# A change to a kernel

A Trainium2 kernel in raw Bass. Each change is traced through the code before it is run; then its result is given, and at the end why.

## The inputs

From the reference program:

~~~python
D_MODEL = 1024
BATCH = 1
SEQ = 512
DEPTH = 2
HEAD_DIM = 64
D_CONV = 512
D_LRU = 512
N_CONV_GROUPS = D_CONV // HEAD_DIM
N_LRU_HEADS = D_LRU // HEAD_DIM
D_MIX = D_CONV + D_LRU
D_IN = 3 * D_CONV + 2 * D_LRU
CONV_A_WIDTH = 3
CONV_B_WIDTH = 4
LRU_C = 8.0
D_FF = 3072
N_EXPERTS = 8
TOP_K = 2
D_FF_EXPERT = 3584
MOE_BLOCK = 128
N_DENSE = (DEPTH + 1) // 2
N_MOE = DEPTH // 2
EPS = 1e-6
kernel_name = "hymba_conv_rglru_moe_trunk"
_drawn_inputs = setup_inputs
def setup_inputs(seed: int = 0) -> dict:
    key = jax.random.key(seed)
    ks = jax.random.split(key, 24)
    f32 = jnp.float32
    def nrm(k, shape, fan_in):
        return jax.random.normal(k, shape, f32) * (fan_in ** -0.5)
    def gain(k, shape):
        return 1.0 + 0.05 * jax.random.normal(k, shape, f32)
    def small(k, shape):
        return 0.02 * jax.random.normal(k, shape, f32)
    u = jax.random.uniform(ks[10], (DEPTH, D_LRU), f32, 0.9, 0.999)
    s_root = u ** (1.0 / LRU_C)
    lam = jnp.log(s_root) - jnp.log1p(-s_root)
    return {
        "x": jax.random.normal(ks[0], (BATCH, SEQ, D_MODEL), f32),
        "norm_mix_g": gain(ks[1], (DEPTH, D_MODEL)),
        "w_in": nrm(ks[2], (DEPTH, D_MODEL, D_IN), D_MODEL),
        "conv_a_w": nrm(ks[3], (DEPTH, CONV_A_WIDTH, D_CONV), CONV_A_WIDTH),
        "conv_a_b": small(ks[4], (DEPTH, D_CONV)),
        "conv_b_w": nrm(ks[5], (DEPTH, CONV_B_WIDTH, D_LRU), CONV_B_WIDTH),
        "conv_b_b": small(ks[6], (DEPTH, D_LRU)),
        "lru_w_r": nrm(ks[7], (DEPTH, N_LRU_HEADS, HEAD_DIM, HEAD_DIM), HEAD_DIM),
        "lru_b_r": small(ks[8], (DEPTH, D_LRU)),
        "lru_w_i": nrm(ks[9], (DEPTH, N_LRU_HEADS, HEAD_DIM, HEAD_DIM), HEAD_DIM),
        "lru_b_i": small(ks[11], (DEPTH, D_LRU)),
        "lru_lambda": lam,
        "mix_out_g": gain(ks[12], (DEPTH, D_MIX)),
        "w_out": nrm(ks[13], (DEPTH, D_MIX, D_MODEL), D_MIX),
        "norm_ffn_g": gain(ks[14], (DEPTH, D_MODEL)),
        "ffn_w1": nrm(ks[15], (N_DENSE, D_MODEL, D_FF), D_MODEL),
        "ffn_w3": nrm(ks[16], (N_DENSE, D_MODEL, D_FF), D_MODEL),
        "ffn_w2": nrm(ks[17], (N_DENSE, D_FF, D_MODEL), D_FF),
        "router_w": nrm(ks[18], (N_MOE, D_MODEL, N_EXPERTS), D_MODEL),
        "expert_w1": nrm(ks[19], (N_MOE, N_EXPERTS, D_MODEL, D_FF_EXPERT), D_MODEL),
        "expert_w3": nrm(ks[20], (N_MOE, N_EXPERTS, D_MODEL, D_FF_EXPERT), D_MODEL),
        "expert_w2": nrm(ks[21], (N_MOE, N_EXPERTS, D_FF_EXPERT, D_MODEL), D_FF_EXPERT),
        "final_g": gain(ks[22], (D_MODEL,)),
    }
def setup_inputs(seed=0):
    import zlib
    import numpy as np
    out = dict(_drawn_inputs(seed))
    spreads = {}
    factors = {'lru_b_r': 4.31, 'lru_b_i': 5.647}
    for name, (base, spread) in spreads.items():
        noise = np.random.default_rng([zlib.crc32(name.encode()), seed]).standard_normal(out[name].shape)
        drawn = base * np.exp(spread * noise) if base else spread * noise
        out[name] = __import__('jax').numpy.asarray(drawn.astype(out[name].dtype))
    for name, factor in factors.items():
        out[name] = (out[name] * factor).astype(out[name].dtype)
    return out
~~~

## The kernel

This version passes the check below. Parts that the changes do not touch are left out, as marked.

~~~python
from contextlib import ExitStack
import concourse.bass as bass
from concourse import mybir
P = 128
F32 = mybir.dt.float32
F32R = mybir.dt.float32r
U32 = mybir.dt.uint32
I32 = mybir.dt.int32
ALU = mybir.AluOpType
ACT = mybir.ActivationFunctionType
AX = mybir.AxisListType.X
D = 1024
T = 512
KD = D // P
TB = T // P
# ... lines 16 to 18 left out
E = 8
EPS = 1e-6
RAW, CONV = 3, 6
UNIT = 2048
MIX_UNITS = 14
SECTIONS = (3, 4, 2, 0, 1)
OUT_ORDER = (0, 2, 3, 1)
FFN_G, MOE_G = 3072 // 256, 3584 // 256
# ... lines 27 to 32 stand in the diff
LEAD = 5
MORE = (2 * T - 1) // WIN
DEEP = (T - 1) // WIN
VIS = E + MORE + 1
# ... lines 37 to 39 left out
MOE_BASE = MIX1_BASE + MIX_UNITS
# ... lines 41 to 46 left out
def build_program(nc, x, norm_mix_g, w_in, conv_a_w, conv_a_b, conv_b_w, conv_b_b, lru_w_r, lru_b_r,
                  lru_w_i, lru_b_i, lru_lambda, mix_out_g, w_out, norm_ffn_g, ffn_w1, ffn_w3, ffn_w2,
                  router_w, expert_w1, expert_w3, expert_w2, final_g, out):
    with ExitStack() as ctx:
# ... lines 51 to 55 left out
        whi = sb("whi", [P, CONV, UNIT], F32R)
        wlo = sb("wlo", [P, CONV, UNIT], F32R)
        XN = sb("XN", [P, 2, KD, T], F32R)
        RES = sb("RES", [P, TB, D], F32)
        OV = sb("OV", [P, 8192], F32)
        hid = sb("hid", [P, 2, 2 * HALF], F32R)
        ident = sb("ident", [P, P], F32)
        tri = sb("tri", [P, P], F32)
        ones = sb("ones", [P, P], F32)
# ... lines 65 to 74 left out
        idx = sb("idx", [P, 2], U32)
        sizes = sb("sizes", [1, E], I32)
        table = sb("table", [1, 8], I32)
        PS = ctx.enter_context(nc.psum_tensor("PS", [P, 8, 512], F32))
# ... lines 79 to 90 left out
        XF = XN.rearrange("p a k n -> p (a k n)")
        XX = XF[:, 0:2 * KD * WIN].rearrange("p (a k n) -> p a k n", a=2, k=KD)
# ... lines 93 to 96 left out
        yt = OV[:, 4608:6656].rearrange("p (b n) -> p b n", b=2)
        c1c = OV[:, 0:2048].rearrange("p (b n) -> p b n", b=2)
        sA, hM = (OV[:, GROUP * i:GROUP * i + GROUP] for i in range(2))
# ... lines 100 to 105 stand in the diff
        m1, i1, m2, i2, gd, zero8 = (vec[:, a:b] for a, b in ((0, 4), (4, 8), (8, 12), (12, 16), (16, 20), (24, 32)))
        extra, cum, cumx, cbase = (rt[12][:, 8 * i:8 * i + 8] for i in range(4))
        pre = OV[:, 6848:6888]
        pos = OV[:, 6912:6952]
        lamw = OV[:, 6656:6784]
        LT = OV[:, 5632:6144]
        S0 = OV[:, 4608:4608 + TB * WIN].rearrange("p (b n) -> p b n", b=TB)
        slots, tokf = OV[:, 5376:5376 + WIN], OV[:, 5568:5568 + TB]
        praw = OV[:, 6784:6848].rearrange("p (k e) -> p k e", k=KD)
        e_T = PS[:, 2:4, :].rearrange("p a (k n) -> p (a k) n", n=P)
# ... lines 116 to 122 stand in the diff
          yout_done sq_done stat_done rt_done yn_done yhi_done ylo_done wout_done res_done
          w1_done w3_done w2_done c1_done s1_done sl_done c3_done s3_done hm_done hh_done hl_done
          hid_zero unit_used up_half a_free h_done T_ready hid_hi hid_ok w1_low w1_sum w1_silu w3_low w3_sum
          y_part y_evac gath_in gT_done ghi_done glo_done y_stored
          log_done log_sb log_T first_sel first_list gd_ok gate_exp sel_ok pos_done addr_ok list_zero zero_out list_out lists_in idx_ok turns sizes_ok table_ok
          fin0 fin1 fin2 fin3 fin_acc fin_ready out_done""".split()
# ... lines 129 to 163 left out
        def mix_gate(eng, l, i):
            if i >= CONV:
                eng.wait_ge(s["z_done"], 10 * l + i - CONV + 1)
            elif l > 0:
                for n in ("w1_done", "w3_done", "w2_done"):
                    eng.wait_ge(s[n], MOE_F)
        def group_gate(eng, part, f, df):
            eng.wait_ge(s[("w1_done", "w3_done", "w2_done")[part]], df + (f - 2))
        def unit_free(eng, du, n):
            eng.wait_ge(s["unit_used"], du + (n + 1))
# ... lines 174 to 184 stand in the diff
            with eng.Fori(0, MORE) as j:
                with eng.If(j < n_more):
                    visit(j + E, *args)
                with eng.Else():
                    eng.nop()
        block = ctx.enter_context(nc.Block())
        @block.sync
        def _(sp):
# ... lines 193 to 198 left out
            for b in range(TB):
                sp.dma_start(RES[:, b, :], x[0, b * P:(b + 1) * P, :]).then_inc(s[f"x{b}"], 16)
                if b == 1:
                    sp.dma_start(gB, norm_mix_g[0].partition_broadcast(P)).then_inc(s["gB0_in"], 16)
            def mixer_units(l):
                for i in range(10):
                    if l == 0 and i == 2:
                        for v, c in rows:
                            sp.dma_start(prow[c:c + v.shape[0], :], v).then_inc(s["prm_in"], 16)
                        sp.dma_start(praw, router_w[0].rearrange("(k p) e -> p k e", p=P)).then_inc(s["rw_in"], 16)
# ... lines 209 to 259 left out
        def _(act):
            act.wait_ge(s["small_ok"], 3)
# ... lines 262 to 264 left out
            act.sem_inc(s["a_free"], 1)
            def split(u0, du, q, halves=(0, 1)):
                r = u0 % RAW
                for h in halves:
                    act.wait_ge(s[f"raw{r}{h}"], q * 16 + 16 * (u0 // RAW + 1))
                    act.activation(whi[:, u0 % CONV, half(h)], raw[:, r, half(h)],
                                   ACT.Copy).then_inc(s["hi_done"], 1)
# ... lines 272 to 420 left out
            def x_split(i):
                act.wait_ge(s["gT_done"], i * 2 + 1)
                for b in range(2):
                    act.activation(XX[:, 0, 4 * b:4 * b + 4, 0:P], PS[:, b, :].rearrange("p (k n) -> p k n", n=P),
                                   ACT.Copy).then_inc(s["ghi_done"], 1)
            def x_split_ext(i):
                act.wait_ge(s["gT_done"], i * 2 + 2)
                act.activation(XX[:, 0, :, P:WIN], e_T[:, :, 0:EXT], ACT.Copy).then_inc(s["ghi_done"], 1)
# ... lines 429 to 433 left out
            def silu(i, g, n):
                act.wait_ge(s["unit_used"], i * UNITS + g * 6 + (CONV + n))
                act.wait_ge(s["h_done"], i * GROUPS + g + 1)
                act.activation(sA, PS[:, 0, :], ACT.Silu).then_inc(s["a_free"], 1)
            def hidden_hi(i, g, bk):
                act.wait_ge(s["T_ready"], i * GROUPS + g + 1)
                act.activation(hidH, PS[:, bk, :], ACT.Copy).then_inc(s["hid_hi"], 1)
            def low_columns(i, g, u, part):
                for p in range(2):
                    if p == 0:
                        act.wait_ge(s["up_half"], i * (2 * GROUPS) + g * 2 + (part + 1))
                    else:
                        act.wait_ge(s["unit_used"], i * UNITS + g * 6 + (CONV + u))
                    act.activation(low[:, pair(p), :], PS[:, pair(p), WIN:2 * WIN],
                                   ACT.Copy).then_inc(s[("w1_low", "w3_low")[part]], 1)
# ... lines 449 to 452 left out
            def heavy_hi(i, g, used):
                act.wait_ge(s["h_done"], i * GROUPS + g + 2)
                act.wait_ge(s["unit_used"], i * UNITS + g * 6 + (CONV + used))
                act.activation(hidH3, hv[:, :, 0:P], ACT.Copy)
                act.activation(hidE3[:, :, 0:EXT], hv[:, :, P:WIN], ACT.Copy).then_inc(s["hid_hi"], 1)
            def light(i):
                silu(i, 0, 2)
                m_split(i, 0, 5, 6, 7, 8)
                hidden_hi(i, 0, 1)
                with act.Fori(1, GROUPS - 1) as g:
                    silu(i, g, 0)
                    m_split(i, g, 3, 4, 5, 6)
                    hidden_hi(i, g, 2)
                    m_split(i, g, 7, 8)
                g = GROUPS - 1
                silu(i, g, 0)
                m_split(i, g, 3, 4, 5, 6)
                hidden_hi(i, g, 2)
                for n in ("w1_low", "w1_silu", "w3_low"):
                    act.sem_inc(s[n], 2 * GROUPS)
            def heavy(i):
                m_split(i, 0, 5, 6)
                low_columns(i, 0, 2, 0)
                heavy_silu(i, 0)
                m_split(i, 0, 7, 8)
                low_columns(i, 0, 4, 1)
                heavy_hi(i, 0, 0)
                with act.Fori(1, GROUPS - 1) as g:
                    m_split(i, g, 3, 4)
                    low_columns(i, g, 0, 0)
                    heavy_silu(i, g)
                    m_split(i, g, 5, 6)
                    low_columns(i, g, 2, 1)
                    m_split(i, g, 7, 8)
                    heavy_hi(i, g, 4)
                g = GROUPS - 1
                m_split(i, g, 3, 4)
                low_columns(i, g, 0, 0)
                heavy_silu(i, g)
                m_split(i, g, 5, 6)
# ... lines 493 to 499 stand in the diff
                    light(i)
                x_split(i + 1)
                x_split_ext(i + 1)
                m_split(i, GROUPS - 1, 7, 8, 9, 10)
                act.wait_ge(s["unit_used"], i * UNITS + (CONV + UNITS))
                act.wait_ge(s["y_stored"], i * 32 + 16)
                if ext:
                    act.activation(yt[0:EXT, 1, :].rearrange("p (a n) -> p a n", a=2), PS[64:64 + EXT, 6:8, :],
                                   ACT.Copy).then_inc(s["y_part"], 1)
                else:
                    act.sem_inc(s["y_part"], 1)
                act.activation(yt[:, 0, :].rearrange("p (a n) -> p a n", a=2), PS[:, 4:6, :],
                               ACT.Copy).then_inc(s["y_evac"], 1)
            for l in range(LAYERS):
# ... lines 514 to 523 left out
                if l == 0:
                    act.wait_ge(s["rw_in"], 16)
                    act.activation(RW[:, :, 0:E], praw, ACT.Copy).then_inc(s["rw_hi"], 1)
# ... lines 527 to 532 left out
                if l:
                    act.wait_ge(s["wout_done"], 2 * TB)
                    for a, b in ((0, TB - 1), (TB - 1, TB)):
                        act.wait_ge(s["log_done"], b)
                        act.activation(LT[0:E, a * P:b * P], PS[0:E, a // 3, a * P:b * P], ACT.Copy).then_inc(s["log_sb"], 1)
                    for i in range(2, LEAD):
                        split(nxt + i, 0, 0)
                if l == 0:
# ... lines 541 to 544 left out
                    for b in range(2):
                        act.wait_ge(s["y_evac"], b + 1)
# ... lines 547 to 553 left out
            x_split(0)
            x_split_ext(0)
            for t in range(4):
# ... lines 557 to 563 stand in the diff
        @block.vector
        def _(dve):
            for n in ("s1_done", "s3_done", "hm_done", "hl_done"):
                dve.sem_inc(s[n], F0)
            for n in ("h_done", "hid_ok"):
                dve.sem_inc(s[n], 1)
            steps = [0]
            def step(ins):
                steps[0] += 1
                ins.then_inc(s["step"], 1)
                dve.wait_ge(s["step"], steps[0])
            def split(u0, du, halves=(0, 1)):
                w = u0 % CONV
                for h in halves:
                    dve.wait_ge(s["hi_done"], du * 2 + (2 * u0 + h + 1))
                    dve.tensor_tensor(wlo[:, w, half(h)], raw[:, u0 % RAW, half(h)], whi[:, w, half(h)].bitcast(F32),
                                      ALU.subtract).then_inc(s["lo_done"], 1)
# ... lines 581 to 587 left out
            def x_lo(n):
                b = n % TB
                if n == 4 * TB - 1:
                    for h in range(2):
                        if h:
                            dve.wait_ge(s["xhi_done"], n + 1)
                        else:
                            dve.wait_ge(s["last_hi"], 1)
                        o = slice(4 * h, 4 * h + 4), slice(b * P, (b + 1) * P)
                        dve.tensor_tensor(XN[:, 1, o[0], o[1]], PS[:, 6 + h, :].rearrange("p (k n) -> p k n", n=P),
                                          XN[:, 0, o[0], o[1]].bitcast(F32),
                                          ALU.subtract).then_inc(s["xlo_done" if h else "last_lo"], 1)
# ... lines 600 to 609 left out
            def start_norm():
                mean(0)
                dve.wait_ge(s["gB0_in"], 16)
# ... lines 613 to 630 left out
            def last_block():
                b, n = TB - 1, 4 * TB - 1
                for h in range(2):
# ... lines 634 to 636 left out
                    else:
                        dve.wait_ge(s["last_wout"], 1)
                    dve.tensor_tensor(RES[:, b, c], RES[:, b, c], PS[:, 2 + h, :],
                                      ALU.add).then_inc(s["res_done" if h else "last_add"], 1)
# ... lines 641 to 794 left out
            def x_split(i):
                for b in range(2):
                    dve.wait_ge(s["ghi_done"], i * 3 + (b + 1))
                    k = slice(4 * b, 4 * b + 4)
                    dve.tensor_tensor(XX[:, 1, k, 0:P], PS[:, b, :].rearrange("p (k n) -> p k n", n=P),
                                      XX[:, 0, k, 0:P].bitcast(F32), ALU.subtract).then_inc(s["glo_done"], 1)
            def x_split_ext(i):
                dve.wait_ge(s["ghi_done"], i * 3 + 3)
                dve.tensor_tensor(XX[:, 1, :, P:WIN], e_T[:, :, 0:EXT], XX[:, 0, :, P:WIN].bitcast(F32),
                                  ALU.subtract).then_inc(s["glo_done"], 1)
# ... lines 805 to 809 left out
            def gated(i, g, n):
                t = i * GROUPS + g
                dve.wait_ge(s["unit_used"], i * UNITS + g * 6 + (CONV + n))
                dve.wait_ge(s["a_free"], t + 2)
                dve.tensor_tensor(hM, PS[:, 2, :], sA, ALU.mult).then_inc(s["h_done"], 1)
            def hidden_lo(i, g, bk):
                dve.wait_ge(s["hid_hi"], i * GROUPS + g + 1)
                dve.tensor_tensor(hidL, PS[:, bk, :], hidH.bitcast(F32), ALU.subtract).then_inc(s["hid_ok"], 1)
            def heavy_sum(i, g, part):
                for p in range(2):
                    dve.wait_ge(s[("w1_low", "w3_low")[part]], i * (2 * GROUPS) + g * 2 + (p + 1))
                    dve.tensor_tensor((up1, hv)[part][:, pair(p), :], PS[:, pair(p), 0:WIN], low[:, pair(p), :],
                                      ALU.add).then_inc(s[("w1_sum", "w3_sum")[part]], 1)
# ... lines 823 to 826 left out
            def heavy_lo(i, g):
                dve.wait_ge(s["hid_hi"], i * GROUPS + g + 1)
                dve.tensor_tensor(hidL3, hv[:, :, 0:P], hidH3.bitcast(F32), ALU.subtract)
                dve.tensor_tensor(hidE3[:, :, 64:64 + EXT], hv[:, :, P:WIN], hidE3[:, :, 0:EXT].bitcast(F32),
                                  ALU.subtract).then_inc(s["hid_ok"], 1)
            def light(i):
                m_split(i, 0, 5, 6)
                gated(i, 0, 4)
                m_split(i, 0, 7, 8)
                hidden_lo(i, 0, 1)
                with dve.Fori(1, GROUPS - 1) as g:
                    m_split(i, g, 3, 4)
                    gated(i, g, 2)
                    m_split(i, g, 5, 6)
                    hidden_lo(i, g, 2)
                    m_split(i, g, 7, 8)
                g = GROUPS - 1
                m_split(i, g, 3, 4)
                gated(i, g, 2)
                m_split(i, g, 5, 6)
                hidden_lo(i, g, 2)
                for n in ("w1_sum", "w3_sum"):
                    dve.sem_inc(s[n], 2 * GROUPS)
            def heavy(i):
                m_split(i, 0, 5, 6)
                heavy_sum(i, 0, 0)
                m_split(i, 0, 7, 8)
                heavy_sum(i, 0, 1)
                heavy_lo(i, 0)
                with dve.Fori(1, GROUPS - 1) as g:
                    m_split(i, g, 3, 4)
                    heavy_sum(i, g, 0)
                    m_split(i, g, 5, 6)
                    heavy_sum(i, g, 1)
                    m_split(i, g, 7, 8)
                    heavy_lo(i, g)
                g = GROUPS - 1
                m_split(i, g, 3, 4)
                heavy_sum(i, g, 0)
# ... lines 866 to 872 stand in the diff
                    light(i)
                x_split(i + 1)
                x_split_ext(i + 1)
                m_split(i, GROUPS - 1, 7, 8, 9, 10)
                dve.wait_ge(s["y_part"], i + 1)
                if ext:
                    dve.tensor_tensor(yt[0:EXT, 1, :].rearrange("p (a n) -> p a n", a=2), PS[0:EXT, 6:8, :],
                                      yt[0:EXT, 1, :].rearrange("p (a n) -> p a n", a=2),
                                      ALU.add).then_inc(s["y_evac"], 1)
                else:
                    dve.sem_inc(s["y_evac"], 1)
# ... lines 884 to 899 left out
            for l in range(LAYERS):
# ... lines 901 to 916 left out
                if l == 0:
                    for h in range(2):
                        with dve.Fori(0, FFN_G // 2 - h) as g:
                            hidden(FFN_BASE + 3 + h * 3 * FFN_G, g * 6, F0 + h * 2 * FFN_G, g * 4, HALF)
                        if h:
                            mean(2 * TB)
                            mean(2 * TB + 1)
                            dve.wait_ge(s["gB_in"], 32)
# ... lines 925 to 931 left out
                        for c in range(2):
                            r = RES[:, 2 * h + c, :].rearrange("p (a n) -> p a n", a=2)
                            dve.tensor_tensor(r, r, PS[:, 4 + 2 * c:6 + 2 * c, :],
                                              ALU.add).then_inc(s["y_evac"], 1)
            def each(v):
                return v.unsqueeze(2).broadcast_to([P, TB, E])
            def every(v):
                return v.unsqueeze(1).broadcast_to([P, TB, E])
            L = PS[:, 2, 0:TB * E].rearrange("p (b e) -> p b e", b=TB)
            eq, k1, L2, k2 = r3[2], r3[3], r3[4], r3[5]
            dve.wait_ge(s["log_T"], 1)
            dve.wait_ge(s["const_ok"], 4)
            def pick(v, m, i, mask):
                step(dve.tensor_reduce(m, v, AX, ALU.max))
                step(dve.tensor_tensor(eq, v, each(m), ALU.is_equal))
# ... lines 947 to 952 stand in the diff
            pick(L2, m2, i2, k2)
            sel0 = pre[:, 0:E]
            pre3 = pre.rearrange("p (b e) -> p b e", e=E)
            step(dve.tensor_tensor(r3[10], k1, k2, ALU.add))
            step(dve.memset(sel0, 0.0))
            for b in range(TB):
                ins = dve.tensor_tensor(pre3[:, b + 1, :], pre3[:, b, :], r3[10][:, b, :], ALU.add)
                if b < TB - 1:
                    step(ins)
            ins.then_inc(s["sel_ok"], 1)
# ... lines 963 to 984 stand in the diff
            step(dve.tensor_tensor_scan(cum, extra, zero8, 0.0, ALU.add, ALU.add))
            step(dve.tensor_tensor(cumx, cum, extra, ALU.subtract))
            step(dve.tensor_scalar(cumx, cumx, float(E - 1), None, ALU.add))
            step(dve.tensor_tensor(cbase, cumx, r3[15][:, 0, :], ALU.subtract))
            w1m = eq
            step(dve.tensor_scalar(w1m, rank, float(WIN), None, ALU.is_ge))
# ... lines 991 to 997 left out
            step(dve.scalar_tensor_tensor(ad, wn, float(VIS), ad, ALU.mult, ALU.add))
            for n, k in enumerate((k1, k2)):
                step(dve.tensor_tensor(eq, ad, k, ALU.mult))
                step(dve.tensor_reduce((i1, i2)[n], eq, AX, ALU.add))
                ins = dve.tensor_copy(addr[:, n, :], (i1, i2)[n])
# ... lines 1003 to 1008 stand in the diff
                step(dve.tensor_scalar(eq[:, 0, :], cum, float(j), None, ALU.is_le))
                step(dve.tensor_reduce(ev[:, j:j + 1], eq[:, 0, :], AX, ALU.add))
            step(dve.tensor_scalar(ev[:, 0:MORE + 1], ev[:, 0:MORE + 1], float(E - 1), None, ALU.min))
            step(dve.tensor_copy(ev[:, 7:8], cum[:, E - 1:E]))
            if MORE + 1 < 7:
                step(dve.memset(ev[:, MORE + 1:7], 0.0))
            dve.tensor_copy(table[:, :], ev[0:1, 0:8]).then_inc(s["table_ok"], 1)
            dve.wait_ge(s["gate_exp"], 1)
# ... lines 1017 to 1029 stand in the diff
                dve.wait_ge(s[f"fin{b}"], 32)
                step(dve.scalar_tensor_tensor(RES[:, b, :], g1, gates[:, 0, b:b + 1], RES[:, b, :], ALU.mult, ALU.add))
                dve.scalar_tensor_tensor(RES[:, b, :], g2, gates[:, 1, b:b + 1], RES[:, b, :], ALU.mult,
# ... lines 1033 to 1048 left out
        def _(pool):
# ... lines 1050 to 1052 left out
            def gain(q, g):
                pool.dma_start(gB, g.partition_broadcast(P)).then_inc(s["gB_in"], 16)
            def gate_weights(l):
                for n, w in enumerate((lru_w_r, lru_w_i)):
                    v = w[l].rearrange("(j two) d e -> two d j e", two=2)
                    for h in range(2):
                        pool.dma_start(BD[64 * h:64 * h + 64, n, :, 64 * h:64 * h + 64], v[h]).then_inc(s["bd_in"], 16)
# ... lines 1060 to 1063 left out
            pool.memset(mhalf, -0.5).then_inc(s["small_ok"], 1)
            pool.memset(eps1, EPS).then_inc(s["small_ok"], 1)
            pool.memset(tiny, 1e-30).then_inc(s["small_ok"], 1)
# ... lines 1067 to 1083 left out
            pool.sem_inc(s["const_ok"], 1)
            pool.wait_ge(s["small_ok"], 3)
# ... lines 1086 to 1100 left out
            for j in range(VIS - E):
                pool.wait_ge(s["w1_done"], F0 + 4 * (j + 1))
                pool.dma_start(y_v[0:P, E + j:E + j + 1, :], zeros).then_inc(s["list_out" if j else "y_stored"], 16)
                pool.dma_start(y_v[P:WIN, E + j:E + j + 1, :], zeros[0:WIN - P]).then_inc(s["list_out"], 16)
# ... lines 1105 to 1116 left out
            pool.dma_start(gF, final_g.partition_broadcast(P)).then_inc(s["gF_in"], 16)
# ... lines 1118 to 1120 left out
            pool.iota(eio, pattern=[[0, TB], [1, E]], base=0, channel_multiplier=0,
                      allow_small_or_imprecise_dtypes=True).then_inc(s["const_ok"], 1)
            pool.iota(slots, pattern=[[1, WIN]], base=0, channel_multiplier=0,
                      allow_small_or_imprecise_dtypes=True).then_inc(s["const_ok"], 1)
            pool.iota(tokf, pattern=[[P, TB]], base=0, channel_multiplier=1,
                      allow_small_or_imprecise_dtypes=True).then_inc(s["const_ok"], 1)
# ... lines 1127 to 1137 left out
            def gather(v, first=False):
                if not first:
                    held(s["gT_done"], v * 2)
                    pool.tensor_copy(idx[:, :], lists[:, :, bass.ds(v, 1)].rearrange("p b one -> p (b one)")
                                     ).then_inc(s["idx_ok"], 1)
# ... lines 1143 to 1147 left out
            def visit(i):
                gather(i + 1)
                held(s["y_evac"], i * 2 + 6)
                for n, (a, b) in enumerate(blocks):
                    pool.dma_start(y_v[a:b, bass.ds(i, 1), :].rearrange("s v n -> s (v n)"),
                                   yt[0:b - a, n, :]).then_inc(s["y_stored"], 16)
                held(s["y_stored"], i * 32 + 48)
                held(s["gath_in"], i * 32 + 64)
# ... lines 1156 to 1182 left out
        def _(pe):
            for n in ("w1_done", "w3_done", "w2_done"):
                pe.sem_inc(s[n], F0)
# ... lines 1186 to 1191 stand in the diff
                    pe.wait_ge(s["s1_done"], MOE_F)
                    pe.wait_ge(s["s3_done"], MOE_F)
                elif q == 2:
                    pe.wait_ge(s["y_evac"], b + 1)
                elif b >= 2:
                    pe.wait_ge(s["xlo_done"], n - 1)
                elif q == 0:
                    pe.wait_ge(s["const_ok"], 1)
# ... lines 1200 to 1203 left out
                for k in range(KD):
                    if n == 4 * TB - 1 and k % 4 == 0:
                        if k:
                            ins.then_inc(s["last_T"], 1)
                            pe.wait_ge(s["xt_done"], n + 1)
                        else:
                            pe.wait_ge(s["last_xt"], 1)
# ... lines 1211 to 1232 left out
            def gate_mm(l, jj, c):
# ... lines 1234 to 1236 left out
                if j == 0:
                    pe.wait_ge(s["bd_in"], 64 * (l + 1))
# ... lines 1239 to 1241 left out
                mm(PS[:, 5, :], BD[:, 1, j, :], xc[:, c, :], True, True).then_inc(s["gate_done"], 1)
# ... lines 1243 to 1251 left out
            def router(b):
# ... lines 1253 to 1255 left out
                for k in range(KD):
                    if b == TB - 1 and k == 0:
                        pe.wait_ge(s["last_lo"], 1)
                    elif b == TB - 1 and k == 4:
                        pe.wait_ge(s["xlo_done"], 4 * TB)
                    mm(PS[0:E, b // 3, cols], RW[:, k, 0:E], XN[:, 0, k, cols], k == 0, False)
                    mm(PS[0:E, b // 3, cols], RW[:, k, E:2 * E], XN[:, 0, k, cols], False, False)
                    ins = mm(PS[0:E, b // 3, cols], RW[:, k, 0:E], XN[:, 1, k, cols], False, k == KD - 1)
# ... lines 1264 to 1272 stand in the diff
                    x_T(0, 2)
                z_tile(l, 0, 1, 0, HALF)
# ... lines 1275 to 1278 left out
                else:
                    pe.wait_ge(s["prm_in"], 128)
                    pe.wait_ge(s["xlo_done"], 3)
                    pe.transpose(PS[:, 4, 0:C_END], prow[0:C_END, :],
                                 ident[0:C_END, 0:C_END]).then_inc(s["prm_T"], 1)
# ... lines 1284 to 1303 left out
                for b, places in ((0, range(4)), (1, range(4)), (0, (4, 5)), (1, (4, 5)), (0, (6, 7)), (1, (6, 7)),
# ... lines 1305 to 1313 left out
                    if l and b == TB - 1:
                        for h in range(2):
# ... lines 1316 to 1321 left out
                            ins.then_inc(s["last_wout" if h == 0 else "wout_done"], 1)
                        x_T(2 * l + 1, 2)
                        continue
                    for pos in places:
                        t = OUT_TILES[pos]
                        if b == 0:
                            pe.wait_ge(s["ylo_done"], 8 * l + pos + 1)
                            pe.wait_ge(s["lo_done"], 2 * (base_of[l] + 10 + pos // 2 + 1))
# ... lines 1330 to 1349 left out
            def up(u0, du, f0, df, t, n, xo):
                b = t % 2
                for part, done, free in ((0, "w1_done", "s1_done"), (1, "w3_done", "s3_done")):
# ... lines 1353 to 1355 left out
                    pe.wait_ge(s[free], df + (f0 + t - 1))
                    bk = 2 * part + b
# ... lines 1358 to 1377 left out
            def channel_mixer(u0, du, f0, df, tiles, n, xo, free, between=None, early=None):
# ... lines 1379 to 1385 left out
                if free is not None:
                    pe.wait_ge(s["y_evac"], free)
# ... lines 1388 to 1410 left out
            def m_up(i, g, n0, part):
                for q in range(2):
                    u = MOE_BASE + n0 + q
                    w = u % CONV
                    for kk in range(4):
                        if kk % 2 == 0:
                            pe.wait_ge(s["lo_done"], i * (2 * UNITS) + g * 12 + (2 * u + kk // 2 + 1))
                        k, a = 4 * q + kk, slice(kk * GROUP, (kk + 1) * GROUP)
                        mm(PS[:, 2 * part, :], XX[:, 0, k, 0:P], whi[:, w, a], k == 0, False)
# ... lines 1420 to 1426 stand in the diff
                    for t in range(4):
                        if q == 0 and t % 2 == 0 and free:
                            pe.wait_ge(s[("w3_sum", "w1_sum")[part]],
                                       i * (2 * GROUPS) + g * 2 + (2 * part - 1 + t // 2))
                        for kk in range(4):
# ... lines 1432 to 1449 stand in the diff
                                a = j * D + h * GROUP
                                ins = mm(PS[:, 4 + h, :], hs[:, t, :], ws[:, w, a:a + GROUP],
                                         opens and hs is hidH3 and ws is whi, closes and hs is hidL3)
                        if ext:
                            for ws in (whi, wlo):
                                for h in range(2):
# ... lines 1456 to 1468 stand in the diff
                    ins = pe.transpose(PS[:, bk, t * P:(t + 1) * P], hM[:, t * P:(t + 1) * P], ident[:, :])
                ins.then_inc(s["T_ready"], 1)
            def light(i):
                pe.wait_ge(s["glo_done"], i * 3 + 2)
# ... lines 1473 to 1492 stand in the diff
                pe.wait_ge(s["hid_ok"], i * GROUPS + (GROUPS + 1))
# ... lines 1494 to 1506 stand in the diff
                gT(i + 1)
                gT_ext()
# ... lines 1509 to 1519 stand in the diff
            def last_turns():
                x_T(2, 0)
# ... lines 1522 to 1526 left out
            mixer(1)
            pe.wait_ge(s["res_done"], 2 * TB)
            for b in range(TB):
# ... lines 1530 to 1549 stand in the diff
def kernel(**inputs):
    import numpy as np
    import concourse.bacc as bacc
# ... lines 1553 to 1563 left out
~~~

## The check

Each version is built for the chip and then run in the instruction-level simulator with its race detector on. The run must end, and the outputs must be finite and agree with the reference within bounds. A version can fail by a data race, a semaphore race, a deadlock, NaN or inf, wrong values, a read of memory that it has not written, or a refusal by the build. The simulator fills memory that was never written with NaN and refuses most reads of bytes that still belong to an earlier tile.

## Change 1, to the kernel above

~~~diff
--- before.py
+++ after.py
@@ -27,6 +27,8 @@
 HALF = T // 2
 WIN = 176
 EXT = WIN - P
+MID = 152
+WIDE = "wide"
 GROUP = 512
 GROUPS = 3584 // GROUP
 UNITS = 6 * GROUPS
@@ -100,6 +102,7 @@
         low, up1, hv = (OV[:, 4 * WIN * i:4 * WIN * (i + 1)].rearrange("p (t n) -> p t n", n=WIN) for i in range(3))
         gF = OV[:, 7168:8192]
         rt = [OV[:, 6656 + 32 * i:6688 + 32 * i] for i in range(16)]
+        above, near, near_at = (rt[1][:, 8 * i:8 * i + TB] for i in range(3))
         r3 = [v.rearrange("p (b e) -> p b e", b=TB) for v in rt]
         eio = r3[15]
         vec = rt[14]
@@ -116,7 +119,7 @@
         x_tok = nc.dram_tensor("x_tok", [T, D], F32)
         y_rows = nc.dram_tensor("y_rows", [VIS * WIN, D], F32)
         l_rows = nc.dram_tensor("l_rows", [WIN * VIS, 1], U32)
-        names = """last_wout last_add last_ss last_xt last_T last_hi last_lo small_ok x0 x1 x2 x3 raw00 raw01 raw10 raw11 raw20 raw21 prm_in bd_in gB0_in gB_in gF_in rw_in
+        names = """near_sel near_pos last_wout last_add last_ss last_xt last_T last_hi last_lo small_ok x0 x1 x2 x3 raw00 raw01 raw10 raw11 raw20 raw21 prm_in bd_in gB0_in gB_in gF_in rw_in
           const_ok bd_zero step prm_T prm_ok lam_exp sp_ok rw_hi rw_ok warm_up
           ss_done mean_done rs_done xt_done xT_done xhi_done xlo_done x_stored
           hi_done lo_done z_done xc_ready gr_used gc_used xa_used gate_done tr_done ti_done T_done S_done
@@ -174,11 +177,11 @@
         def first_windows(eng, visit):
             eng.wait_ge(s["sizes_ok"], 1)
             with eng.Fori(0, E) as v:
-                c = eng.value_load(sizes[0:1, bass.ds(v, 1)], min_val=0, max_val=1)
+                c = eng.value_load(sizes[0:1, bass.ds(v, 1)], min_val=0, max_val=2)
                 with eng.If(c < 1):
-                    visit(v, False)
+                    visit(v, None)
                 with eng.Else():
-                    visit(v, True)
+                    visit(v, c)
         def further_windows(eng, visit, *args):
             eng.wait_ge(s["table_ok"], 1)
             n_more = eng.value_load(table[0:1, 7:8], min_val=0, max_val=MORE)
@@ -493,7 +496,8 @@
                 low_columns(i, g, 2, 1)
                 heavy_hi(i, g, 4)
                 act.sem_inc(s["a_free"], GROUPS)
-            def visit(i, ext):
+            def visit(i, c):
+                ext = c is not None
                 if ext:
                     heavy(i)
                 else:
@@ -557,7 +561,7 @@
                 act.activation(hidE3[:, t, :], ident[:, :], ACT.Copy).then_inc(s["hid_zero"], 1)
             act.wait_ge(s["hid_zero"], 4)
             first_windows(act, visit)
-            further_windows(act, visit, True)
+            further_windows(act, visit, WIDE)
             for b in range(TB):
                 act.wait_ge(s["fin_acc"], b + 1)
                 squares(4 * TB + b, PS[:, 2 * (b % 2):2 * (b % 2) + 2, :].rearrange("p a n -> p (a n)"))
@@ -866,7 +870,8 @@
                 m_split(i, g, 5, 6)
                 heavy_sum(i, g, 1)
                 heavy_lo(i, g)
-            def visit(i, ext):
+            def visit(i, c):
+                ext = c is not None
                 if ext:
                     heavy(i)
                 else:
@@ -947,6 +952,21 @@
                 step(dve.scalar_tensor_tensor(eq, eio, -float(E), eq, ALU.add, ALU.mult))
                 step(dve.tensor_reduce(i, eq, AX, ALU.min))
                 step(dve.scalar_tensor_tensor(mask, eio, -float(E), each(i), ALU.add, ALU.is_equal))
+            step(dve.tensor_copy(near_at, L[:, :, 0]))
+            step(dve.tensor_tensor(eq, L, each(near_at), ALU.is_gt))
+            step(dve.tensor_reduce(above, eq, AX, ALU.add))
+            dve.tensor_scalar(near, above, 2.0, None, ALU.is_lt).then_inc(s["near_sel"], 1)
+            dve.wait_ge(s["near_pos"], 1)
+            step(dve.tensor_copy(near_at, PS[:, 1, 40:44]))
+            for b in range(TB):
+                ins = dve.tensor_scalar(S0[:, b, :], slots, near_at[:, b:b + 1], near[:, b:b + 1],
+                                        ALU.is_equal, ALU.mult)
+            ins.then_inc(s["first_sel"], 1)
+            split(MOE_BASE + 2, 0, (0,))
+            dve.wait_ge(s["first_list"], 1)
+            dve.tensor_copy(idx[:, 0:1], PS[:, 3, 0:1])
+            dve.tensor_copy(idx[0:WIN - P, 1:2], PS[0:WIN - P, 3, 1:2]).then_inc(s["idx_ok"], 1)
+            split(MOE_BASE + 2, 0, (1,))
             pick(L, m1, i1, k1)
             step(dve.tensor_scalar(L2, k1, -2.0, 1.0, ALU.mult, ALU.add))
             step(dve.scalar_tensor_tensor(L2, L2, BIG, L, ALU.mult, ALU.min))
@@ -963,22 +983,15 @@
             dve.wait_ge(s["sel_ok"], 1)
             dve.tensor_tensor(gd, m2, m1, ALU.subtract).then_inc(s["gd_ok"], 1)
             step(dve.memset(zero8, 0.0))
-            step(dve.memset(yt[0:WIN - P, 1, :], 0.0))
             dve.wait_ge(s["pos_done"], 1)
             step(dve.tensor_copy(pos, PS[:, 1, 0:40]))
             rank = pos[:, 0:32].rearrange("p (b e) -> p b e", b=TB)
             count = pos[:, 32:40]
             wn, ad = r3[11], r3[13]
-            for b in range(TB):
-                ins = dve.tensor_scalar(S0[:, b, :], slots, pos[:, E * b:E * b + 1], r3[10][:, b, 0:1],
-                                        ALU.is_equal, ALU.mult)
-            ins.then_inc(s["first_sel"], 1)
             step(dve.tensor_scalar(cum, count, float(P), None, ALU.is_gt))
+            step(dve.scalar_tensor_tensor(cum, count, float(MID), cum, ALU.is_gt, ALU.add))
             dve.tensor_copy(sizes[:, :], cum[0:1, :]).then_inc(s["sizes_ok"], 1)
             dve.wait_ge(s["sizes_ok"], 1)
-            dve.wait_ge(s["first_list"], 1)
-            dve.tensor_copy(idx[:, 0:1], PS[:, 3, 0:1])
-            dve.tensor_copy(idx[0:WIN - P, 1:2], PS[0:WIN - P, 3, 1:2]).then_inc(s["idx_ok"], 1)
             step(dve.tensor_scalar(extra, count, float(WIN), None, ALU.is_gt))
             for d in range(2, DEEP + 1):
                 step(dve.scalar_tensor_tensor(extra, count, float(WIN * d), extra, ALU.is_gt, ALU.add))
@@ -1003,6 +1016,11 @@
                 if n == 0:
                     step(ins)
             ins.then_inc(s["addr_ok"], 1)
+            x_split(0)
+            x_split_ext(0)
+            for i in range(3, LEAD):
+                split(MOE_BASE + i, 0)
+            step(dve.memset(yt[0:WIN - P, 1, :], 0.0))
             step(dve.memset(m1, 0.0))
             ev = rt[0]
             for j in range(MORE + 1):
@@ -1017,13 +1035,8 @@
             step(dve.tensor_scalar(gates[:, 0, :], gates[:, 1, :], 1.0, None, ALU.add))
             step(dve.reciprocal(gates[:, 0, :], gates[:, 0, :]))
             step(dve.tensor_tensor(gates[:, 1, :], gates[:, 1, :], gates[:, 0, :], ALU.mult))
-            split(MOE_BASE + 2, 0)
-            x_split(0)
-            x_split_ext(0)
-            for i in range(3, LEAD):
-                split(MOE_BASE + i, 0)
             first_windows(dve, visit)
-            further_windows(dve, visit, True)
+            further_windows(dve, visit, WIDE)
             dve.wait_ge(s["gF_in"], 16)
             def add_experts(b):
                 g1, g2 = (OV[:, D * (j % 7):D * (j % 7) + D] for j in (2 * b, 2 * b + 1))
@@ -1186,6 +1199,9 @@
             pe.sem_inc(s["unit_used"], CONV)
             def mm(out_, lhsT, rhs, start, stop):
                 return pe.matmul(out_, lhsT, rhs, start=start, stop=stop, skip_group_check=True)
+            def keep_busy(n, bk):
+                for _ in range(n):
+                    mm(PS[:, bk, 0:P], ident[:, :], ones[:, :], True, True)
             def x_T(q, b):
                 n = q * TB + b
                 if q == 2 and b < 2:
@@ -1264,9 +1280,12 @@
                 ins.then_inc(s["log_done"], 1)
             def mixer(l):
                 if l == 0:
+                    pe.wait_ge(s["const_ok"], 1)
+                    keep_busy(10, 6)
                     x_T(0, 0)
                     x_T(0, 1)
                     pe.wait_ge(s["ss_done"], TB)
+                    keep_busy(14, 3)
                 pe.wait_ge(s["xlo_done"], 8 * l + 2)
                 z_tile(l, 0, 0, 0, HALF)
                 if l == 0:
@@ -1420,7 +1439,7 @@
                         mm(PS[:, 2 * part, :], XX[:, 0, k, 0:P], wlo[:, w, a], False, False)
                         ins = mm(PS[:, 2 * part, :], XX[:, 1, k, 0:P], whi[:, w, a], False, k == KD - 1)
                     ins.then_inc(s["unit_used"], 1)
-            def heavy_up(i, g, n0, part, free):
+            def heavy_up(i, g, n0, part, free, width):
                 for q in range(2):
                     u = MOE_BASE + n0 + q
                     w = u % CONV
@@ -1432,18 +1451,21 @@
                             if t == 0 and kk % 2 == 0:
                                 pe.wait_ge(s["lo_done"], i * (2 * UNITS) + g * 12 + (2 * u + kk // 2 + 1))
                             k, a = 4 * q + kk, slice(kk * GROUP + t * P, kk * GROUP + (t + 1) * P)
-                            mm(PS[:, t, 0:2 * WIN], whi[:, w, a], XX[:, :, k, :], k == 0, False)
-                            ins = mm(PS[:, t, 0:WIN], wlo[:, w, a], XX[:, 0, k, :], False, k == KD - 1)
+                            both = PS[:, t, 0:2 * WIN].rearrange("p (a n) -> p a n", a=2)
+                            mm(both[:, :, 0:width], whi[:, w, a], XX[:, :, k, 0:width], k == 0, False)
+                            ins = mm(PS[:, t, 0:width], wlo[:, w, a], XX[:, 0, k, 0:width], False, k == KD - 1)
                         if q and t == 1:
                             ins.then_inc(s["up_half"], 1)
                     ins.then_inc(s["unit_used"], 1)
-            def m_down(i, g, n0, first, last, ext):
+            def m_down(i, g, n0, first, last, ext, quarters=(0, 1, 2, 3)):
                 for q in range(2):
                     u = MOE_BASE + n0 + q
                     w = u % CONV
                     for j in range(2):
+                        t = 2 * q + j
+                        if t not in quarters:
+                            continue
                         pe.wait_ge(s["lo_done"], i * (2 * UNITS) + g * 12 + (2 * u + j + 1))
-                        t = 2 * q + j
                         opens, closes = first and t == 0, last and t == 3
                         for hs, ws in ((hidH3, whi), (hidH3, wlo), (hidL3, whi)):
                             for h in range(2):
@@ -1456,13 +1478,15 @@
                                     a = j * D + h * GROUP
                                     ins = mm(PS[:, 6 + h, :], hidE3[:, t, :], ws[:, w, a:a + GROUP],
                                              opens and ws is whi, closes and ws is wlo)
-                    ins.then_inc(s["unit_used"], 1)
+                        if j:
+                            ins.then_inc(s["unit_used"], 1)
             def group_down(i, g, ext):
                 with pe.If(g < 2):
                     pe.wait_ge(s["y_evac"], i * 2 + 4)
-                    m_down(i, g, 2, True, False, ext)
+                    m_down(i, g, 2, True, False, ext, (0,))
                 with pe.Else():
-                    m_down(i, g, 2, False, False, ext)
+                    m_down(i, g, 2, False, False, ext, (0,))
+                m_down(i, g, 2, False, False, ext, (1, 2, 3))
             def m_T(i, g, bk):
                 pe.wait_ge(s["h_done"], i * GROUPS + g + 2)
                 for t in range(4):
@@ -1473,20 +1497,16 @@
                 m_up(i, 0, 0, 0)
                 pe.wait_ge(s["glo_done"], i * 3 + 3)
                 m_up(i, 0, 2, 1)
-                pe.wait_ge(s["a_free"], i * GROUPS + 2)
-                m_up(i, 1, -2, 0)
-                m_T(i, 0, 1)
-                m_up(i, 1, 0, 1)
-                pe.wait_ge(s["y_evac"], i * 2 + 4)
-                pe.wait_ge(s["hid_ok"], i * GROUPS + 2)
-                m_down(i, 1, 2, True, False, False)
-                m_T(i, 1, 2)
-                with pe.Fori(2, GROUPS) as g:
+                with pe.Fori(1, GROUPS) as g:
                     pe.wait_ge(s["a_free"], i * GROUPS + g + 1)
                     m_up(i, g, -2, 0)
+                    with pe.If(g < 2):
+                        m_T(i, 0, 1)
+                    with pe.Else():
+                        pe.wait_ge(s["hid_ok"], i * GROUPS + g + 1)
+                    m_up(i, g, 0, 1)
                     pe.wait_ge(s["hid_ok"], i * GROUPS + g + 1)
-                    m_up(i, g, 0, 1)
-                    m_down(i, g, 2, False, False, False)
+                    group_down(i, g, False)
                     m_T(i, g, 2)
                 pe.wait_ge(s["a_free"], i * GROUPS + (GROUPS + 1))
                 gT(i + 1)
@@ -1494,13 +1514,22 @@
                 gT_ext()
                 m_down(i, 0, UNITS - 2, False, True, False)
                 pe.sem_inc(s["up_half"], 2 * GROUPS)
-            def heavy(i):
+            def heavy_ups(i, g, n0, free, c):
+                def both(width):
+                    heavy_up(i, g, n0, 0, free, width)
+                    heavy_up(i, g, n0 + 2, 1, True, width)
+                if c is WIDE:
+                    both(WIN)
+                else:
+                    with pe.If(c < 2):
+                        both(MID)
+                    with pe.Else():
+                        both(WIN)
+            def heavy(i, c):
                 pe.wait_ge(s["glo_done"], i * 3 + 3)
-                heavy_up(i, 0, 0, 0, False)
-                heavy_up(i, 0, 2, 1, True)
+                heavy_ups(i, 0, 0, False, WIDE)
                 with pe.Fori(1, GROUPS) as g:
-                    heavy_up(i, g, -2, 0, True)
-                    heavy_up(i, g, 0, 1, True)
+                    heavy_ups(i, g, -2, True, c)
                     pe.wait_ge(s["hid_ok"], i * GROUPS + g + 1)
                     group_down(i, g, True)
                 pe.wait_ge(s["w3_sum"], i * (2 * GROUPS) + 2 * GROUPS)
@@ -1509,11 +1538,11 @@
                 pe.wait_ge(s["hid_ok"], i * GROUPS + (GROUPS + 1))
                 m_down(i, 0, UNITS - 2, False, True, True)
                 pe.sem_inc(s["T_ready"], GROUPS)
-            def visit(i, ext):
-                if ext:
-                    heavy(i)
+            def visit(i, c):
+                if c is None:
+                    light(i)
                 else:
-                    light(i)
+                    heavy(i, c)
             mixer(0)
             pe.wait_ge(s["xlo_done"], 6)
             pe.wait_ge(s["res_done"], 4)
@@ -1530,20 +1559,36 @@
                 pe.wait_ge(s["log_sb"], 1 if b < TB - 1 else 2)
                 ins = pe.transpose(PS[:, 2, E * b:E * b + E], LT[0:E, b * P:b * P + P], ident[0:E, 0:E])
             ins.then_inc(s["log_T"], 1)
-            pe.wait_ge(s["sel_ok"], 1)
-            mm(PS[:, 1, 0:32], tri[:, :], rt[10], True, False)
-            mm(PS[:, 1, 0:32], ones[:, :], pre[:, 0:32], False, True)
-            mm(PS[:, 1, 32:40], ones[:, :], pre[:, 32:40], True, True).then_inc(s["pos_done"], 1)
+            keep_busy(4, 4)
+            pe.wait_ge(s["near_sel"], 1)
+            mm(PS[:, 1, 40:44], tri[:, :], near, True, False)
+            for b in range(TB - 1):
+                ins = mm(PS[:, 1, 41 + b:44], ones[:, :], near[:, b:b + 1].broadcast_to([P, TB - 1 - b]), False,
+                         b == TB - 2)
+            ins.then_inc(s["near_pos"], 1)
+            keep_busy(8, 4)
             pe.wait_ge(s["first_sel"], 1)
             for b in range(TB):
                 mm(PS[:, 3, 0:1], S0[:, b, 0:P], tokf[:, b:b + 1], b == 0, b == TB - 1)
             for b in range(TB):
                 ins = mm(PS[0:WIN - P, 3, 1:2], S0[:, b, P:WIN], tokf[:, b:b + 1], b == 0, b == TB - 1)
             ins.then_inc(s["first_list"], 1)
+            keep_busy(14, 4)
+            pe.wait_ge(s["sel_ok"], 1)
+            mm(PS[:, 1, 0:32], tri[:, :], rt[10], True, False)
+            mm(PS[:, 1, 0:32], ones[:, :], pre[:, 0:32], False, True)
+            mm(PS[:, 1, 32:40], ones[:, :], pre[:, 32:40], True, True).then_inc(s["pos_done"], 1)
+            keep_busy(10, 4)
+            pe.wait_ge(s["sizes_ok"], 1)
             gT(0)
             gT_ext()
+            for n in range(3):
+                pe.wait_ge(s["ghi_done"], n + 1)
+                keep_busy(4, 4)
+            pe.wait_ge(s["glo_done"], 2)
+            keep_busy(4, 4)
             first_windows(pe, visit)
-            further_windows(pe, visit, True)
+            further_windows(pe, visit, WIDE)
 _INS = ["x", "norm_mix_g", "w_in", "conv_a_w", "conv_a_b", "conv_b_w", "conv_b_b", "lru_w_r", "lru_b_r",
         "lru_w_i", "lru_b_i", "lru_lambda", "mix_out_g", "w_out", "norm_ffn_g", "ffn_w1", "ffn_w3", "ffn_w2",
         "router_w", "expert_w1", "expert_w3", "expert_w2", "final_g"]
~~~

### Trace

**Step 1. Hunks in diff order.**
- Constants: `MID = 152` and `WIDE`.
- `above, near, near_at` alias `rt[1]`, that is OV 6688 onward, 4 columns each at +0, +8 and +16.
- Two new semaphores, `near_sel` and `near_pos`.
- `first_windows` loads c in 0..2 and passes None or c.
- ACT and DVE `visit` derive `ext = c is not None`.
- DVE: new early selection for expert 0; the S0 and idx work moves before `pick`; `sizes` becomes 0/1/2; `x_split(0)`, the splits and the yt memset move.
- PE: `keep_busy` on banks 6, 3 and 4; `heavy_up` gains a width; `m_down` gains quarters; `light` is rolled into one loop; `near_pos` matmuls go to bank 1, columns 40:44; `gT(0)` waits `sizes_ok`.

**Step 2. Is `near` the same mask as the old `r3[10][:, b, 0:1]`?** `above` counts logits strictly greater than expert 0's. `pick` takes the maximum and then the smallest index, so expert 0 wins every tie. Expert 0 is in the top two exactly when `above < 2`. The chain `near_at`, `eq`, `above` is stepped, each op has at most one PSUM input (L), and L is behind `log_T`. The mask is the same.

**Step 3. Are the positions the same?** `tri @ near` opens columns 40:44. Then b=0 adds block 0's count to 41:44, b=1 adds to 42:44, and b=2 adds to 43:44. Block 3 therefore receives counts 0+1+2, as `pre` does. Only the first matmul has start, so the bits of 40:44 are set and the later ones add, as the Trainium skill's PSUM page states. The moving operand `near[:, b:b+1].broadcast_to(...)` steps 0 in the free dim and dim 0 is untouched. Positions agree with `rank` for expert 0, so list and address match.

**Step 4. Order around bank 1.** Old contents are logits of block 3; ACT read them before `log_sb` 2, which PE waited for. DVE copies 40:44 in a `step`, then builds S0 and increments `first_sel`. PE writes bank 1 again (pos) only after `first_sel` and `sel_ok`. `gT(0)` writes banks 0 and 1: could it overrun DVE's `pos` copy? That copy is stepped before `sizes_ok`, and PE now has `pe.wait_ge(s["sizes_ok"], 1)`. That line replaces the order formerly given by `first_sel`.

**Step 5. Banks 2 and 3.** `gT_ext` writes 2:4. L is last read before `sel_ok`. The idx copies of bank 3 precede `idx_ok` and, in DVE order, `sizes_ok`. Matmuls into bank 3 for the list run while DVE works on SBUF (`first_list` wait). No overlap there.

**Step 6. Do the `near` buffers have other tenants?** `near_at` is rewritten after its reader `eq` is stepped. `near` is read by PE after `near_sel`, and by DVE after `near_pos`. Before `first_windows`, the printed later users are rt[0], 2 to 5, 8 to 15; `pre` at 6848 is rt[6] and rt[7]. lamw is mixer data, older than `log_T`. The place of `gates` is left out.

**Step 7. S0 is written earlier.** It covers OV 4608:5312. LT starts at 5632, slots at 5376, tokf at 5568, so there is no overlap. `const_ok` 4 precedes. Where `zeros` lives is left out.

**Step 8. DVE's early `split(MOE_BASE + 2, 0, (0,))`.** It waits `hi_done`; ACT splits units +2 to +4 after `log_sb`, waiting for nothing later from DVE in the printed lines. Raw slots for +3 and +4 need units +0 and +1, already done. wlo's old unit, MOE_BASE−4, was read by matmuls that complete in order before the transposes of `log_T`. `lo_done` order is unchanged.

**Step 9. Is there a cycle?** DVE near_sel → PE near_pos → DVE first_sel → PE first_list → DVE idx_ok → Pool gather. PE then waits `sel_ok`, which DVE reaches without further PE work. `pos_done`, `sizes_ok`, `gT(0)`, ACT `x_split(0)`, DVE `x_split(0)` follow. DVE's `addr_ok` comes before `x_split(0)`, so Pool's list work is not held. `table_ok` and the gates come after it; nothing printed that feeds the first gather needs them. Pool's exact order is left out. PE's `ghi_done` 1..3 and `glo_done` 2 are all reached. No cycle appears.

**Step 10. yt memset.** It covers OV 5632:6656 on partitions 0:48, overlapping LT, whose readers ended at `log_T`. Every store of yt needs `y_evac`, which DVE raises after the memset; ACT's write of yt block 1 needs `unit_used` of a heavy visit, which depends on later DVE sums. Ordered.

**Step 11. sizes.** (count > 128), then (count > 152) + that: 0, 1 or 2. c=1 means 129..152 rows, so width 152 covers every live row.

**Step 12. What do columns 152:176 and 328:352 hold at c=1?** Group 0 always uses WIDE. From g=1 on, `both[:, :, 0:width]` starts banks 0..3, clearing bits but not data. `heavy_sum` and `low` still read all columns and get group 0's finite w3 data. Would reading cleared-bit data be refused? `mm(PS[:, 1, 32:40], ..., True, True)` already cleared bank 1 before `pos` read 0:32, so data survives. The stale columns become hidden rows 152..175, which are distinct stationary columns and so distinct y rows that no address names. No growth occurs: each group multiplies the same stale values. N=2·152=304 fits a bank, and shapes [P,2,152] match.

**Step 13. `m_down` quarters.** Call (0,): t=0 only, j=0, no increment. Call (1,2,3): t=1 increments, t=2 does not, t=3 does. Two increments per group, as before. `opens` happens only in the g<2 branch with t=0.

**Step 14. Rolled `light`.** g=1: `a_free` i·7+2, up part 0, `m_T(i, 0, 1)`, up part 1, `hid_ok` i·7+2, down, `m_T(i,1,2)`. g=2: `hid_ok` i·7+3 before part 1 writes bank 2, protecting the transposes there. g=6: `hid_ok` i·7+7. This equals the former sequence, with `y_evac` inside `group_down`. `heavy_ups` passes n0=−2 and 0, as before.

**Step 15. `keep_busy` banks.** Bank 4 after `log_T`: `router(3)` waited `xlo_done` 16 and PE waited `res_done` 2·TB, so x and mixer readers are past; later bank 4 readers come after `m_down`, which starts afresh. Bank 6 at the start has no earlier reader. Bank 3 after `x_T(0,1)`: could ACT or DVE be reading a transpose there? `x_lo` reads 6+h for b=3, `xlo_done` n−1 shows two alternating buffers, and `x_T(2,b)` waits for banks 4+2b, so the buffers are 4:6 and 6:8. Bank 3 is outside both.

**Step 16. Is `ones` written by `const_ok` 1?** `keep_busy(10, 6)` is its first early read. The lone `pool.sem_inc(s["const_ok"], 1)` follows left-out lines and the iotas make up 2 to 4. It reads as the end of building ident, tri and ones, but the `ones` write is not printed.

**Step 17. Weighing.** No printed line yields a fault. The riskiest new access is the early read of `ones`, which rests on the unprinted fill before `const_ok`. Next is `gT(0)` over bank 1, closed by the `sizes_ok` wait. A pass is the likely outcome; if wrong, a race or unwritten read at `ones` would be met first.

Verdict before the run: it passes the check (chance of passing: 81 in 100).

### Result

The version passed the check.

## Why change 1 passed

A near version failed with a data race:

~~~text
PsumBankConflict: PSUM bank conflict (core 0): PE WRITE(PS) and the earlier DVE READ(PS) both use PSUM bank 1, partitions 0-31, and nothing orders them: the earlier instruction is DVE instruction #685 and engine PE is only synchronized with DVE instructions through #682.
Prior Instruction I-3288 : DVE TensorCopy wait:S[pos_done]>=1 out=[dt.float32@OV_set+6912:[[8192, 128], [1, 40]]] in=[dt.float32@PS_set+512:[[4096, 128], [1, 40]]]  update:S[step]++1
[cut]
~~~

From that version to this one:

~~~diff
--- before.py
+++ after.py
@@ -1580,4 +1580,5 @@
             mm(PS[:, 1, 32:40], ones[:, :], pre[:, 32:40], True, True).then_inc(s["pos_done"], 1)
             keep_busy(10, 4)
+            pe.wait_ge(s["sizes_ok"], 1)
             gT(0)
             gT_ext()
~~~

The change moves expert 0's selection ahead of `pick`, so the S0 build and its `first_sel` increment now come before DVE's `step(dve.tensor_copy(pos, PS[:, 1, 0:40]))`. Before the change, PE's wait on `first_sel`, which stood after that copy, also kept PE off bank 1 until `pos` had been read. After the change nothing in `first_sel` covers the copy.

PE's `gT(0)` then writes PSUM bank 1 (`x_split` reads banks 0 and 1 after `gT_done`). `pe.wait_ge(s["sizes_ok"], 1)` restores the order: the `pos` copy is stepped, then `cum` is computed, and only afterwards does `dve.tensor_copy(sizes[:, :], cum[0:1, :])` raise `sizes_ok`.

The near version lacks exactly that line. Its message names the DVE TensorCopy waiting on `pos_done`, from `PS_set+512` with 40 columns, against a PE write in bank 1, with PE synchronized only through DVE #682 while the copy is #685. The PE instruction is cut; `gT(0)` is the likely one. The deciding rule is in the message and in the PSUM page: two engines on one bank and partition quadrant need an order, whatever the columns.

On a chip. No chip run of this version is shown, and a pass in the simulator leaves that open.

The trace in hindsight. The forecast was right. Step 4 decided it: it asked whether `gT(0)` could overrun the `pos` copy and closed that with `sizes_ok`, naming `first_sel` as the former guard; the near run shows the same pair of accesses. One reason in step 15 is false. Step 16 rested on the unprinted fill of `ones`, steps 6 and 7 on the unprinted places of `gates` and `zeros`, step 9 on Pool's unprinted order; the pass settles these for the simulator. Step 15 inferred the transpose banks from waits, since the body of `x_T` is partly left out, and it misread one: `x_T(2, b)` with `b < 2` waits for `s1_done` and `s3_done`, which free the banks 0 to 3 of `up` (`bk = 2 * part + b`), and only b = 2 and 3 wait for `y_evac`. Those waits therefore do not show that every transpose buffer lies in banks 4 to 7; that bank 3 is free for `keep_busy(14, 3)` is borne out only by the pass.

To carry over. When a producer's signal is moved earlier in its engine's order, list what else that wait was protecting, here a later PSUM read of the same bank, and check that some other wait still covers it.
